# Normalisation and modulation before the FFNs and the second mixer: separate prompt and sample paths that write the high and low operand halves directly

A Trainium2 kernel in Tile, reviewed for correctness before it was run.

## The reference

~~~python
import jax, jax.numpy as jnp
from jax import lax
import numpy as np
D_MODEL = 1024
BATCH = 1
SEQ = 512
DEPTH = 2
DEC_BATCH = 8
DEC_SEQ = 8
PAST_LEN = 4096
PAGE_SIZE = 128
F32 = jnp.float32
EPS = 1e-6
N_EVEN = (DEPTH + 1) // 2
N_ODD = DEPTH // 2
D_FF = 2816
GLA_H = 4
GLA_DK = D_MODEL // 16
GLA_DV = D_MODEL // 8
GLA_LOWRANK = 16
GLA_TAU = 16.0
GLA_CHUNK = 64
GLA_QK_W = GLA_H * GLA_DK
GLA_V_W = GLA_H * GLA_DV
GMLP_G = 4
GMLP_DG = D_MODEL // 8
GMLP_W = GMLP_G * GMLP_DG
GMLP_CHUNK = 128
AB_SPLITS = (GLA_QK_W, 2 * GLA_QK_W, 2 * GLA_QK_W + GLA_V_W, 2 * GLA_QK_W + 2 * GLA_V_W,
             2 * GLA_QK_W + 2 * GLA_V_W + GLA_LOWRANK, 2 * GLA_QK_W + 2 * GLA_V_W + GLA_LOWRANK + GMLP_W)
AB_IN = 2 * GLA_QK_W + 2 * GLA_V_W + GLA_LOWRANK + 2 * GMLP_W
AB_MIX = GLA_V_W + GMLP_W
ML_INNER = 2 * D_MODEL
ML_H = 4
ML_DH = ML_INNER // ML_H
ML_CONV = 4
ML_BLOCK = 4
ML_NB = ML_INNER // ML_BLOCK
ML_CHUNK = 128
kernel_name = 'hybrid_gla_gmlp_mlstm_macaron_step'
def _rms_norm(x, g):
    xf = x.astype(F32)
    y = xf * lax.rsqrt(jnp.mean(xf * xf, axis=-1, keepdims=True) + EPS)
    return (y * g.astype(F32)).astype(x.dtype)
def _head_layer_norm(x, g):
    xf = x.astype(F32)
    mu = jnp.mean(xf, axis=-1, keepdims=True)
    xc = xf - mu
    var = jnp.mean(xc * xc, axis=-1, keepdims=True)
    return (xc * lax.rsqrt(var + EPS) * g.astype(F32)).astype(x.dtype)
def _modulate(x, shift, scale):
    return x * (1.0 + scale[:, None, :]) + shift[:, None, :]
def _swiglu(x, w_gate, w_up, w_down):
    return (jax.nn.silu(x @ w_gate) * (x @ w_up)) @ w_down
def _to_chunks(a, L):
    B, H, T = a.shape[:3]
    return jnp.moveaxis(a.reshape(B, H, T // L, L, *a.shape[3:]), 2, 0)
def _from_chunks(a):
    a = jnp.moveaxis(a, 0, 2)
    B, H, NC, L = a.shape[:4]
    return a.reshape(B, H, NC * L, *a.shape[4:])
def _gla_chunk(S, inp):
    q, k, v, log_a = inp
    L = q.shape[2]
    causal = jnp.tril(jnp.ones((L, L), dtype=bool))
    b = jnp.cumsum(log_a.astype(F32), axis=2)
    rel = jnp.where(causal[:, :, None], b[:, :, :, None, :] - b[:, :, None, :, :], -jnp.inf)
    scores = jnp.einsum('bhtd,bhsd,bhtsd->bhts', q, k, jnp.exp(rel))
    o = jnp.einsum('bhts,bhsv->bhtv', scores, v) + jnp.einsum('bhtd,bhdv->bhtv', q * jnp.exp(b), S)
    b_last = b[:, :, -1:, :]
    S_new = jnp.exp(b_last)[:, :, 0, :, None] * S + jnp.einsum('bhsd,bhsv->bhdv', k * jnp.exp(b_last - b), v)
    return S_new.astype(S.dtype), o
def _gla_scan(S, q, k, v, log_a):
    T = q.shape[2]
    L = GLA_CHUNK if T % GLA_CHUNK == 0 else T
    S, o = lax.scan(_gla_chunk, S, (_to_chunks(q, L), _to_chunks(k, L), _to_chunks(v, L), _to_chunks(log_a, L)))
    return S, _from_chunks(o)
def _spatial_gate(u, vb, ws, bs):
    B, T = vb.shape[:2]
    L = GMLP_CHUNK if T % GMLP_CHUNK == 0 else T
    w = jnp.tril(ws[:, :L, :L])
    vc = vb.reshape(B, T // L, L, GMLP_G, GMLP_DG)
    z = jnp.einsum('gts,bnsgc->bntgc', w, vc) + bs[:, :L].T[None, None, :, :, None]
    return u * z.reshape(B, T, GMLP_G, GMLP_DG)
def _ab_mixer(h, S, w_in, w_a2, b_a, g_norm, v_norm, ws, bs, w_out):
    B, T, _ = h.shape
    q, k, vg, g, a_lr, u, vb = jnp.split(h @ w_in, AB_SPLITS, axis=-1)
    log_a = jax.nn.log_sigmoid((a_lr @ w_a2 + b_a).astype(F32)) / GLA_TAU
    def heads(a, d):
        return a.reshape(B, T, GLA_H, d).transpose(0, 2, 1, 3)
    S_new, o = _gla_scan(S, heads(q, GLA_DK) * GLA_DK ** -0.5, heads(k, GLA_DK), heads(vg, GLA_DV), heads(log_a, GLA_DK))
    o = _rms_norm(o.transpose(0, 2, 1, 3).astype(h.dtype), g_norm).reshape(B, T, GLA_V_W) * jax.nn.silu(g)
    vb = _rms_norm(vb.reshape(B, T, GMLP_G, GMLP_DG), v_norm)
    yb = _spatial_gate(u.reshape(B, T, GMLP_G, GMLP_DG), vb, ws, bs).reshape(B, T, GMLP_W)
    out = jnp.concatenate([o, yb], axis=-1) @ w_out
    return out, S_new, vb.reshape(B, T, GMLP_W)
def _mlstm_chunk(carry, inp):
    C, n, m = carry
    q, k, v, ig, lf = inp
    L = q.shape[2]
    causal = jnp.tril(jnp.ones((L, L), dtype=bool))
    F = jnp.cumsum(lf.astype(F32), axis=-1)
    igf = ig.astype(F32)
    mf = m.astype(F32)
    log_d = jnp.where(causal, F[..., :, None] - F[..., None, :] + igf[..., None, :], -jnp.inf)
    log_inter = F + mf[..., None]
    m_t = jnp.maximum(log_inter, jnp.max(log_d, axis=-1))
    d = jnp.exp(log_d - m_t[..., None])
    w_inter = jnp.exp(log_inter - m_t)
    s = jnp.einsum('bhtd,bhsd->bhts', q, k) * d
    num = jnp.einsum('bhts,bhsv->bhtv', s, v) + w_inter[..., None] * jnp.einsum('bhvd,bhtd->bhtv', C, q)
    den = jnp.sum(s, axis=-1) + w_inter * jnp.einsum('bhd,bhtd->bht', n, q)
    h = num / jnp.maximum(jnp.abs(den), jnp.exp(-m_t))[..., None]
    m_new = m_t[..., -1]
    w_rows = jnp.exp(F[..., -1:] - F + igf - m_new[..., None])
    decay_prev = jnp.exp(F[..., -1] + mf - m_new)
    C_new = decay_prev[..., None, None] * C + jnp.einsum('bhsv,bhsd->bhvd', v * w_rows[..., None], k)
    n_new = decay_prev[..., None] * n + jnp.einsum('bhs,bhsd->bhd', w_rows, k)
    return (C_new.astype(C.dtype), n_new.astype(n.dtype), m_new.astype(m.dtype)), h
def _mlstm_scan(C, n, m, q, k, v, ig, lf):
    T = q.shape[2]
    L = ML_CHUNK if T % ML_CHUNK == 0 else T
    (C, n, m), h = lax.scan(_mlstm_chunk, (C, n, m),
                            (_to_chunks(q, L), _to_chunks(k, L), _to_chunks(v, L), _to_chunks(ig, L), _to_chunks(lf, L)))
    return C, n, m, _from_chunks(h)
def _blockdiag(x, w):
    B, T, _ = x.shape
    return jnp.einsum('btni,nio->btno', x.reshape(B, T, ML_NB, ML_BLOCK), w).reshape(B, T, ML_INNER)
def _mlstm_mixer(h, C, n, m, conv_buf, w_in, conv_w, conv_b, wq, wk, wv, w_gates, b_gates, g_norm, skip, w_out):
    B, T, _ = h.shape
    xm, z = jnp.split(h @ w_in, 2, axis=-1)
    x_ext = jnp.concatenate([conv_buf.astype(xm.dtype), xm], axis=1)
    new_buf = x_ext[:, T:]
    xc = jax.nn.silu(sum(x_ext[:, j:j + T] * conv_w[j] for j in range(ML_CONV)) + conv_b)
    q = _blockdiag(xc, wq)
    k = _blockdiag(xc, wk)
    v = _blockdiag(xm, wv)
    gates = (jnp.concatenate([q, k, v], axis=-1) @ w_gates + b_gates).astype(F32)
    ig = gates[..., :ML_H].transpose(0, 2, 1)
    lf = jax.nn.log_sigmoid(gates[..., ML_H:]).transpose(0, 2, 1)
    def heads(a):
        return a.reshape(B, T, ML_H, ML_DH).transpose(0, 2, 1, 3)
    C, n, m, hh = _mlstm_scan(C, n, m, heads(q), heads(k) * ML_DH ** -0.5, heads(v), ig, lf)
    hh = hh.transpose(0, 2, 1, 3).astype(h.dtype)
    hn = _head_layer_norm(hh, g_norm.reshape(ML_H, ML_DH)).reshape(B, T, ML_INNER)
    out = (hn + skip * xc) * jax.nn.silu(z)
    return out @ w_out, C, n, m, new_buf
def _trunk(x, c, gla_S, ml_C, ml_n, ml_m, ml_conv, W):
    s_out, v_out, c_out, n_out, m_out, conv_out = [], [], [], [], [], []
    cs = jax.nn.silu(c)
    for l in range(DEPTH):
        mod = cs @ W['ada_w'][l] + W['ada_b'][l]
        sh1, sc1, g1, sh2, sc2, g2, sh3, sc3, g3 = jnp.split(mod, 9, axis=-1)
        h = _modulate(_rms_norm(x, W['ffn_norm'][l, 0]), sh1, sc1)
        x = x + 0.5 * g1[:, None, :] * _swiglu(h, W['ffn_w_gate'][l, 0], W['ffn_w_up'][l, 0], W['ffn_w_down'][l, 0])
        h = _modulate(_rms_norm(x, W['mix_norm'][l]), sh2, sc2)
        if l % 2 == 0:
            e = l // 2
            mix, s_new, v_rows = _ab_mixer(h, gla_S[e], W['ab_w_in'][e], W['gla_w_a2'][e], W['gla_b_a'][e],
                                           W['gla_norm'][e], W['gmlp_norm'][e], W['gmlp_ws'][e], W['gmlp_bs'][e],
                                           W['ab_w_out'][e])
            s_out.append(s_new)
            v_out.append(v_rows)
        else:
            o = l // 2
            mix, C_new, n_new, m_new, buf_new = _mlstm_mixer(
                h, ml_C[o], ml_n[o], ml_m[o], ml_conv[o], W['ml_w_in'][o], W['ml_conv_w'][o], W['ml_conv_b'][o],
                W['ml_wq'][o], W['ml_wk'][o], W['ml_wv'][o], W['ml_w_gates'][o], W['ml_b_gates'][o],
                W['ml_norm'][o], W['ml_skip'][o], W['ml_w_out'][o])
            c_out.append(C_new)
            n_out.append(n_new)
            m_out.append(m_new)
            conv_out.append(buf_new)
        x = x + g2[:, None, :] * mix
        h = _modulate(_rms_norm(x, W['ffn_norm'][l, 1]), sh3, sc3)
        x = x + 0.5 * g3[:, None, :] * _swiglu(h, W['ffn_w_gate'][l, 1], W['ffn_w_up'][l, 1], W['ffn_w_down'][l, 1])
    shf, scf = jnp.split(cs @ W['final_ada_w'] + W['final_ada_b'], 2, axis=-1)
    y = _modulate(_rms_norm(x, W['final_norm']), shf, scf)
    return (y, jnp.stack(s_out), jnp.stack(v_out), jnp.stack(c_out), jnp.stack(n_out), jnp.stack(m_out),
            jnp.stack(conv_out))
def setup_inputs(seed: int = 0) -> dict:
    key = jax.random.key(seed)
    ks = iter(jax.random.split(key, 48))
    D = D_MODEL
    def nrm(shape, scale):
        return jax.random.normal(next(ks), shape, F32) * scale
    def gain(shape):
        return 1.0 + nrm(shape, 0.02)
    inp = {}
    inp['x_prompt'] = nrm((BATCH, SEQ, D), 1.0)
    inp['x_sample'] = nrm((DEC_BATCH, DEC_SEQ, D), 1.0)
    inp['c_prompt'] = nrm((BATCH, D), 1.0)
    inp['c_sample'] = nrm((DEC_BATCH, D), 1.0)
    inp['state_gla_S'] = nrm((N_EVEN, DEC_BATCH, GLA_H, GLA_DK, GLA_DV), GLA_DK ** -0.5)
    inp['state_mlstm_C'] = nrm((N_ODD, DEC_BATCH, ML_H, ML_DH, ML_DH), ML_DH ** -0.5)
    inp['state_mlstm_n'] = nrm((N_ODD, DEC_BATCH, ML_H, ML_DH), ML_DH ** -0.5)
    inp['state_mlstm_m'] = nrm((N_ODD, DEC_BATCH, ML_H), 1.0)
    inp['state_mlstm_conv'] = nrm((N_ODD, DEC_BATCH, ML_CONV - 1, ML_INNER), 1.0)
    inp['ada_w'] = nrm((DEPTH, D, 9 * D), 0.5 * D ** -0.5)
    inp['ada_b'] = nrm((DEPTH, 9 * D), 0.02)
    inp['ffn_norm'] = gain((DEPTH, 2, D))
    inp['ffn_w_gate'] = nrm((DEPTH, 2, D, D_FF), D ** -0.5)
    inp['ffn_w_up'] = nrm((DEPTH, 2, D, D_FF), D ** -0.5)
    inp['ffn_w_down'] = nrm((DEPTH, 2, D_FF, D), D_FF ** -0.5)
    inp['mix_norm'] = gain((DEPTH, D))
    inp['ab_w_in'] = nrm((N_EVEN, D, AB_IN), D ** -0.5)
    inp['gla_w_a2'] = nrm((N_EVEN, GLA_LOWRANK, GLA_QK_W), GLA_LOWRANK ** -0.5)
    inp['gla_b_a'] = nrm((N_EVEN, GLA_QK_W), 0.02)
    inp['gla_norm'] = gain((N_EVEN, GLA_DV))
    inp['gmlp_norm'] = gain((N_EVEN, GMLP_DG))
    inp['gmlp_ws'] = nrm((N_EVEN, GMLP_G, GMLP_CHUNK, GMLP_CHUNK), GMLP_CHUNK ** -0.5)
    inp['gmlp_bs'] = gain((N_EVEN, GMLP_G, GMLP_CHUNK))
    inp['ab_w_out'] = nrm((N_EVEN, AB_MIX, D), AB_MIX ** -0.5)
    inp['ml_w_in'] = nrm((N_ODD, D, 2 * ML_INNER), D ** -0.5)
    inp['ml_conv_w'] = nrm((N_ODD, ML_CONV, ML_INNER), ML_CONV ** -0.5)
    inp['ml_conv_b'] = nrm((N_ODD, ML_INNER), 0.02)
    inp['ml_wq'] = nrm((N_ODD, ML_NB, ML_BLOCK, ML_BLOCK), ML_BLOCK ** -0.5)
    inp['ml_wk'] = nrm((N_ODD, ML_NB, ML_BLOCK, ML_BLOCK), ML_BLOCK ** -0.5)
    inp['ml_wv'] = nrm((N_ODD, ML_NB, ML_BLOCK, ML_BLOCK), ML_BLOCK ** -0.5)
    inp['ml_w_gates'] = nrm((N_ODD, 3 * ML_INNER, 2 * ML_H), (3 * ML_INNER) ** -0.5)
    inp['ml_b_gates'] = jnp.concatenate(
        [nrm((N_ODD, ML_H), 0.1), jnp.linspace(3.0, 6.0, ML_H, dtype=F32)[None, :] + nrm((N_ODD, ML_H), 0.1)], axis=-1)
    inp['ml_norm'] = gain((N_ODD, ML_INNER))
    inp['ml_skip'] = gain((N_ODD, ML_INNER))
    inp['ml_w_out'] = nrm((N_ODD, ML_INNER, D), ML_INNER ** -0.5)
    inp['final_norm'] = gain((D,))
    inp['final_ada_w'] = nrm((D, 2 * D), 0.5 * D ** -0.5)
    inp['final_ada_b'] = nrm((2 * D,), 0.02)
    return inp
def reference(x_prompt, x_sample, c_prompt, c_sample, state_gla_S, state_mlstm_C, state_mlstm_n, state_mlstm_m,
              state_mlstm_conv, ada_w, ada_b, ffn_norm, ffn_w_gate, ffn_w_up, ffn_w_down, mix_norm, ab_w_in,
              gla_w_a2, gla_b_a, gla_norm, gmlp_norm, gmlp_ws, gmlp_bs, ab_w_out, ml_w_in, ml_conv_w, ml_conv_b,
              ml_wq, ml_wk, ml_wv, ml_w_gates, ml_b_gates, ml_norm, ml_skip, ml_w_out, final_norm, final_ada_w,
              final_ada_b):
    W = {'ada_w': ada_w, 'ada_b': ada_b, 'ffn_norm': ffn_norm, 'ffn_w_gate': ffn_w_gate, 'ffn_w_up': ffn_w_up,
         'ffn_w_down': ffn_w_down, 'mix_norm': mix_norm, 'ab_w_in': ab_w_in, 'gla_w_a2': gla_w_a2,
         'gla_b_a': gla_b_a, 'gla_norm': gla_norm, 'gmlp_norm': gmlp_norm, 'gmlp_ws': gmlp_ws,
         'gmlp_bs': gmlp_bs, 'ab_w_out': ab_w_out, 'ml_w_in': ml_w_in, 'ml_conv_w': ml_conv_w,
         'ml_conv_b': ml_conv_b, 'ml_wq': ml_wq, 'ml_wk': ml_wk, 'ml_wv': ml_wv, 'ml_w_gates': ml_w_gates,
         'ml_b_gates': ml_b_gates, 'ml_norm': ml_norm, 'ml_skip': ml_skip, 'ml_w_out': ml_w_out,
         'final_norm': final_norm, 'final_ada_w': final_ada_w, 'final_ada_b': final_ada_b}
    dt = x_prompt.dtype
    B = x_prompt.shape[0]
    z_gla = jnp.zeros((N_EVEN, B, GLA_H, GLA_DK, GLA_DV), dt)
    z_C = jnp.zeros((N_ODD, B, ML_H, ML_DH, ML_DH), dt)
    z_n = jnp.zeros((N_ODD, B, ML_H, ML_DH), dt)
    z_m = jnp.zeros((N_ODD, B, ML_H), dt)
    z_conv = jnp.zeros((N_ODD, B, ML_CONV - 1, ML_INNER), dt)
    y_p, s_p, _, c_p, n_p, m_p, cv_p = _trunk(x_prompt, c_prompt, z_gla, z_C, z_n, z_m, z_conv, W)
    y_s, s_s, v_s, c_s, n_s, m_s, cv_s = _trunk(x_sample, c_sample, state_gla_S, state_mlstm_C, state_mlstm_n,
                                                state_mlstm_m, state_mlstm_conv, W)
    return (y_p, y_s, s_p, s_s, v_s, c_p, c_s, n_p, n_s, m_p, m_s, cv_p, cv_s)
_first_inputs = setup_inputs
def setup_inputs(seed=0):
    import zlib
    import numpy as np
    out = dict(_first_inputs(seed))
    spreads = {}
    factors = {'ffn_norm': 8.0,
     'gla_b_a': 6.041,
     'gla_norm': 194.618,
     'gmlp_norm': 25.557,
     'gmlp_bs': 46.569,
     'ml_norm': 200.0,
     'ml_skip': 200.0,
     'final_norm': 7.46,
     'final_ada_b': 2.811}
    for name, (base, spread) in spreads.items():
        noise = np.random.default_rng([zlib.crc32(name.encode()), seed]).standard_normal(out[name].shape)
        drawn = base * np.exp(spread * noise) if base else spread * noise
        out[name] = __import__('jax').numpy.asarray(drawn.astype(out[name].dtype))
    for name, factor in factors.items():
        out[name] = (out[name] * factor).astype(out[name].dtype)
    return out
_narrow_inputs = setup_inputs
def setup_inputs(seed=0):
    out = dict(_narrow_inputs(seed))
    wider = {'gmlp_norm': 3.34, 'gmlp_bs': 5.16, 'ml_norm': 4.66, 'ml_skip': 7.03}
    for name, times in wider.items():
        mean = out[name].mean()
        out[name] = (mean + times * (out[name] - mean)).astype(out[name].dtype)
    return out
_drawn_inputs = setup_inputs
def setup_inputs(seed=0):
    import zlib
    import numpy as np
    out = dict(_drawn_inputs(seed))
    spreads = {}
    factors = {}
    for name, (base, spread) in spreads.items():
        noise = np.random.default_rng([zlib.crc32(name.encode()), seed]).standard_normal(out[name].shape)
        drawn = base * np.exp(spread * noise) if base else spread * noise
        out[name] = __import__('jax').numpy.asarray(drawn.astype(out[name].dtype))
    for name, factor in factors.items():
        out[name] = (out[name] * factor).astype(out[name].dtype)
    return out
~~~

## The kernel before

This version passed the check below.

Parts that the change does not touch are left out, as marked.

~~~python
from contextlib import ExitStack
import numpy as np
import concourse.bass as bass
import concourse.tile as tile
from concourse import mybir
F32 = mybir.dt.float32
F32R = mybir.dt.float32r
AF = mybir.ActivationFunctionType
ALU = mybir.AluOpType
AX = mybir.AxisListType
PSUM = bass.MemoryType.PSUM
P = 128
D = 1024
KD = 8
TP = 512
NS = 8
LS = 8
TS = NS * LS
T = TP + TS
HT = T // 2
KS = list(range(8))
NC = 1 + NS
FF = 2816
MH = 4
MB = 16
NF = FF // P
FGROUPS = [8, 7, 7]
EPS = 1e-6
# ... lines 29 to 80 left out
ML = {"cw": (16, 4), "cb": (16,), "gbi": (1,), "gbf": (1,), "m0": (8,), "gn": (16,), "skip": (16,), "nT": (4, 4, 8),
      "tri": (128,), "neg": (32,), "sel": (4,), "lok": (1,), "lov": (1,), "one": (1,)}
MW = {"wg": (3, 16, 4, 8), "wb": (3, 16, 4), "hist": (16, 8, 3), "seli": (128,), "self": (128,)}
# ... lines 84 to 94 left out
class Trunk:
    def __init__(self, ctx, tc, ins, outs):
        self.tc, self.nc, self.ins, self.outs = tc, tc.nc, ins, outs
        pool = lambda name, bufs=1, **kw: ctx.enter_context(tc.tile_pool(name=name, bufs=bufs, **kw))
# ... lines 99 to 105 left out
        self.x = c.tile([P, KD, T], F32, name="x")
        self.sh = c.tile([P, 7, KD, NC], F32, name="sh")
        self.am = c.tile([P, 7, KD, NC], F32, name="am")
        self.gm = c.tile([P, 6, KD, NC], F32, name="gm")
        self.adab = c.tile([P, 160], F32, name="adab")
        self.gn = c.tile([P, 7, KD], F32, name="gn")
        self.ones = c.tile([P, P], F32, name="ones")
        self.ident = c.tile([P, P], F32, name="ident")
        self.eps = c.tile([P, 1], F32, name="eps")
        self.cs = c.tile([P, KD, 32], F32, name="cs")
# ... lines 116 to 130 left out
    def w_load(self, upto):
        while self.n_load < min(upto, len(self.units)):
            off, n = self.units[self.n_load]
            t = self.wp.tile([P, 1024], F32, name="wraw", tag="wraw", bufs=3)
# ... lines 135 to 137 left out
    def w_split(self, upto):
        nc = self.nc
        while self.n_split < min(upto, len(self.pieces)):
# ... lines 141 to 143 left out
            hi = self.wp.tile([P, 512], F32R, name="whi", tag="whi", bufs=4)
            lo = self.wp.tile([P, 512], F32R, name="wlo", tag="wlo", bufs=4)
            nc.scalar.copy(hi[:, :n], raw)
            nc.vector.tensor_tensor(out=lo[:, :n], in0=raw, in1=hi[:, :n].bitcast(F32), op=ALU.subtract)
            self.split[self.n_split] = (hi, lo)
            self.n_split += 1
# ... lines 150 to 152 left out
    def piece(self):
# ... lines 154 to 156 left out
        return self.split.pop(i)
    def tile3(self, ps, wh, wl, xh, xl, start, stop):
        mm = self.nc.tensor.matmul
        c = self.cut
        parts = [(slice(512 - c, 512), slice(0, c)), (slice(512, 512 + T - c), slice(c, T))]
        for j, (w, xx) in enumerate(((wh, xh), (wh, xl), (wl, xh))):
            for o, t in parts[::-1] if self.there and j == 1 else parts:
                mm(ps[:w.shape[1], o], w, xx[:, t], start=start and j == 0, stop=stop and j == 2)
    def psum(self):
        return self.psd.tile([P, 1024], F32, name="psd", tag="psd")
    def cols(self, ps):
        return ps[:, 512 - self.cut:512 - self.cut + T]
    def dense_gen(self, xs, order, evac):
        ps = self.psum()
        n = len(order)
        for j in range(n):
            if j % 4 == 0:
                wh, wl = self.piece()
            c = slice(j % 4 * P, j % 4 * P + P)
            k = order[j]
            self.tile3(ps, wh[:, c], wl[:, c], xs[0][k], xs[1][k], j == 0, j == n - 1)
# ... lines 178 to 186 left out
    def pair_gen(self, xs, order):
        ps = [self.psum() for _ in range(2)]
        for j in range(len(order)):
            if j % 4 == 0:
                ws = [self.piece(), self.piece()]
            c = slice(j % 4 * P, j % 4 * P + P)
            for (wh, wl), p in zip(ws, ps):
                self.tile3(p, wh[:, c], wl[:, c], xs[0][order[j]], xs[1][order[j]], j == 0, j == len(order) - 1)
# ... lines 195 to 197 left out
    def ada_dma(self, upto):
        while self.ada_load < min(upto, 80):
            t = self.adap.tile([P, 2048], F32, name="adaw", tag="adaw")
# ... lines 201 to 203 left out
    def ada_gen(self):
        nc = self.nc
        for g in range(10):
            ps = self.psa.tile([P, 512], F32, name="psa", tag="psa")
# ... lines 208 to 215 left out
            sb = self.adas.tile([P, 512], F32, name="adasb", tag="adasb", bufs=1)
            nc.vector.tensor_copy(sb, ps)
            yield
            pt = self.psa.tile([P, 4, 4, 32], F32, name="psa", tag="psa")
# ... lines 220 to 222 left out
            mod = self.adas.tile([P, 16, NC], F32, name="mod", tag="mod", bufs=1)
            mv = mod.rearrange("p (j c) r -> p c j r", c=4)
            bv = self.adab[:, b0:b0 + 16].rearrange("p (j c) -> p c j", c=4)
            for cc in range(4):
                nc.vector.tensor_tensor(out=mv[:, cc], in0=pt[:, cc, :, :NC], in1=bv[:, cc].unsqueeze(2).to_broadcast([P, 4, NC]), op=ALU.add)
            for s in range(2):
                self.mod_post(g * 2 + s, mod[:, s * 8:s * 8 + 8, :])
            self.ada_done = g + 1
            yield
    def mod_post(self, blk, m):
# ... lines 233 to 235 left out
        if w % 3 == 0:
            nc.vector.tensor_copy(self.sh[:, s], m)
        elif w % 3 == 1:
            nc.vector.scalar_tensor_tensor(out=self.am[:, s], in0=m, scalar=1.0,
                                           in1=self.gn[:, s, :].unsqueeze(2).to_broadcast([P, KD, NC]), op0=ALU.add, op1=ALU.mult)
        else:
            nc.vector.tensor_scalar(out=self.gm[:, s], in0=m, scalar1=1.0 if w == 5 else 0.5, scalar2=None, op0=ALU.mult)
    def fill(self, n):
        for _ in range(n):
            if next(self.ada, 0) == 0:
                return
            self.ada_step += 1
    def fill_mm(self, n):
        while n and self.ada_step % 10 < 8:
            self.fill(1)
            n -= 1
    def ada_to(self, g):
        while self.ada_done < g:
            self.fill(1)
    def log_exp(self):
        self.nc.scalar.preload_act_table_set("natural_log_exp_and_others")
    def rsqrt(self, out, in_, scale, tmp):
        self.nc.scalar.activation(tmp, in_, AF.Ln, bias=self.eps[:tmp.shape[0]], scale=scale)
        self.nc.scalar.activation(out, tmp, AF.Exp, scale=-0.5)
    def sumsq(self, k, ss):
        nc = self.nc
        if k == 0:
            self.sqa = self.work.tile([P, T], F32, name="sqa", tag="sqa", bufs=1)
        sq = self.work.tile([P, T], F32, name="sq", tag="sq") if k else self.sqa
        nc.scalar.activation(sq, self.x[:, k, :], AF.Square)
        if 0 < k < KD - 1:
            nc.vector.tensor_tensor(out=self.sqa, in0=self.sqa, in1=sq, op=ALU.add)
        if k >= KD - 2:
            src = self.sqa if k == KD - 2 else sq
            for a in range(2):
                nc.tensor.matmul(ss[a][:, :HT], self.ones, src[:, a * HT:(a + 1) * HT], start=k == KD - 2, stop=k == KD - 1)
    def ps1(self):
        return self.psc.tile([P, 512], F32, name="psc", tag="psc")
    def ss_tiles(self):
        return [self.ps1() for _ in range(2)]
    def norm(self, s, ss, hook=None, mid=None):
        with self.tc.tile_pool(name=f"norm{s}", bufs=1, reuse_waits="tile") as pool:
            self.norm_in(pool, s, ss, hook, mid)
    def norm_in(self, pool, s, ss, hook, mid):
        nc = self.nc
        tt = nc.vector.tensor_tensor
        self.adas = pool
        rstd = self.rstd(pool, ss)
        am, sh = self.am[:, s], self.sh[:, s]
        bc = lambda v, k: v[:, k, 1:].unsqueeze(2).to_broadcast([P, NS, LS])
        def scaled(k):
            y = pool.tile([P, T], F32, name="yn", tag="yn", bufs=4)
            eng = nc.vector if k in (0, 1, 4) else nc.gpsimd
            eng.tensor_tensor(out=y, in0=self.x[:, k, :], in1=rstd, op=ALU.mult)
            return y
        def lo(k, y):
            tt(out=self.xl[:, k, :], in0=y, in1=self.xh[:, k, :].bitcast(F32), op=ALU.subtract)
        ys = [scaled(k) for k in range(3)]
        if mid is not None:
            mid()
        for k in range(KD):
            y = ys[k]
            ysm = y[:, TP:].rearrange("p (b t) -> p b t", b=NS)
            nc.scalar.activation(y[:, :TP], y[:, :TP], AF.Identity, bias=sh[:, k, 0:1], scale=am[:, k, 0:1])
            tt(out=ysm, in0=ysm, in1=bc(am, k), op=ALU.mult)
            tt(out=ysm, in0=ysm, in1=bc(sh, k), op=ALU.add)
            nc.scalar.copy(self.xh[:, k, :], y)
            if k:
                lo(k - 1, ys[k - 1])
            if hook is not None:
                hook(k, y)
            if k + 3 < KD:
                ys.append(scaled(k + 3))
        lo(KD - 1, ys[KD - 1])
    def rstd(self, pool, ss):
        rstd = pool.tile([P, T], F32, name="rstd")
        for a in range(2):
            self.nc.scalar.activation(rstd[:, a * HT:(a + 1) * HT], ss[a][:, :HT], AF.Ln, bias=self.eps, scale=1.0 / D)
        self.nc.scalar.activation(rstd, rstd, AF.Exp, scale=-0.5)
        return rstd
    def final(self, s, ss):
        nc = self.nc
        am, sh = self.am[:, s], self.sh[:, s]
        with self.phase("fin") as pool:
            y = pool.tile([P, KD, TP], F32, name="y")
            ys = pool.tile([P, KD, TS], F32, name="ys")
            rstd = self.rstd(pool, ss)
            sm = ys.rearrange("p k (b t) -> p k b t", b=NS)
            bc = lambda v: v[:, :, 1:].unsqueeze(3).to_broadcast([P, KD, NS, LS])
            gt = nc.gpsimd.tensor_tensor
            gt(out=ys, in0=self.x[:, :, TP:], in1=rstd[:, TP:].unsqueeze(1).to_broadcast([P, KD, TS]), op=ALU.mult)
            gt(out=sm, in0=sm, in1=bc(am), op=ALU.mult)
            gt(out=sm, in0=sm, in1=bc(sh), op=ALU.add)
            for k in range(KD):
                nc.vector.tensor_tensor(out=y[:, k], in0=self.x[:, k, :TP], in1=rstd[:, :TP], op=ALU.mult)
                nc.scalar.activation(y[:, k], y[:, k], AF.Identity, bias=sh[:, k, 0:1], scale=am[:, k, 0:1])
                nc.sync.dma_start(self.outs["yp"][k], y[:, k])
                if k == 4:
                    nc.sync.dma_start(self.outs["ys"], ys)
    def hilo(self, y, hi, lo):
        self.nc.scalar.copy(hi, y)
        self.nc.vector.tensor_tensor(out=lo, in0=y, in1=hi.bitcast(F32), op=ALU.subtract)
    def x_add(self, m, ps, g):
        nc = self.nc
        x = self.x[:, m, :]
        xp = x[:, :TP]
        nc.vector.scalar_tensor_tensor(out=xp, in0=ps[:, :TP], scalar=g[:, m, 0:1], in1=xp, op0=ALU.mult, op1=ALU.add)
        t = self.work.tile([P, TS], F32, name="xs", tag="xs")
        nc.vector.tensor_tensor(out=t.rearrange("p (b t) -> p b t", b=NS), in0=ps[:, TP:].rearrange("p (b t) -> p b t", b=NS),
                                in1=g[:, m, 1:].unsqueeze(2).to_broadcast([P, NS, LS]), op=ALU.mult)
        nc.vector.tensor_tensor(out=x[:, TP:], in0=x[:, TP:], in1=t, op=ALU.add)
    def ada_pool(self, ctx, name, bufs, stop):
        self.adap = ctx.enter_context(self.tc.tile_pool(name=name, bufs=bufs, reuse_waits="tile"))
        self.adas = self.adap
        self.ada_ahead, self.ada_stop = bufs - 1, stop
    def first_norm(self, ss):
        self.norm(0, ss, hook=lambda k, y: self.w_split(4 if k else 0), mid=self.first_rows)
    def first_rows(self):
        self.fill(1)
        self.w_split(2)
# ... lines 356 to 360 left out
    def ffn(self, l, i, ss, fills, gap):
# ... lines 362 to 364 left out
        if s:
            self.norm(s, ss, mid=self.split_next)
        else:
            self.first_norm(ss)
        with ExitStack() as ctx:
# ... lines 370 to 374 left out
            for gi, n in enumerate(FGROUPS):
                hh = [hp.tile([P, T], F32R, name=f"hh{j}", tag=f"hh{j}") for j in range(n)]
                hl = [hp.tile([P, T], F32R, name=f"hl{j}", tag=f"hl{j}") for j in range(n)]
                self.there = gi == 0 or left > 0
                for j in range(n):
                    if gi == 0 and j == 0:
                        pg, pu = self.dense_pair(xs, KS)
                        if self.ada_step % 10 == 8:
# ... lines 383 to 387 left out
                    sg = hp.tile([P, T], F32, name="sg", tag="sg", bufs=2)
# ... lines 389 to 394 left out
                    h = hp.tile([P, T], F32, name="h", tag="h", bufs=2)
# ... lines 396 to 406 left out
                for m in range(KD):
                    ps = self.dense((hh, hl), range(n))
                    if last and m:
                        self.sumsq(m - 1, ss)
                    self.x_add(m, ps, self.gm[:, s])
                    if last and not fills:
                        self.ada_dma(min(self.ada_load + 1, self.ada_stop))
                f0 += n
# ... lines 415 to 417 left out
    def xk(self):
        return [self.xh[:, k, :] for k in range(KD)], [self.xl[:, k, :] for k in range(KD)]
    def finish(self, ss):
        self.fill_mm(1)
        self.sumsq(KD - 1, ss)
        self.fill_mm(7)
    def pump(self, n):
        while n and self.queue:
            try:
                next(self.queue[0])
# ... lines 428 to 430 left out
    def pump_until(self, ready):
        while not ready():
            self.pump(1)
    def drive(self, gen):
        for n in gen:
            self.pump(n or 0)
    def tokens(self, i):
        return slice(i * P, min((i + 1) * P, T))
    def rows_gen(self, evac):
        mm = self.nc.tensor.matmul
        acc = [self.psd.tile([P, 2, 512], F32, name="psd", tag="psd") for _ in range(2)]
        ps = [acc[i // 2][:, i % 2, :] for i in range(4)] + [self.ps1()[:TS]]
        for k in range(KD):
            wh, wl = self.piece()
            for j, (w, xx) in enumerate(((wh, self.xh), (wh, self.xl), (wl, self.xh))):
                for i in range(5):
                    mm(ps[i], xx[:, k, self.tokens(i)], w, start=k == 0 and j == 0, stop=k == KD - 1 and j == 2)
                if k < KD - 1 or j < 2:
                    yield
# ... lines 450 to 452 left out
    def mixer0(self, ss):
# ... lines 454 to 457 left out
        with ExitStack() as ctx:
            pool = lambda name: self.tc.tile_pool(name=name, bufs=1, reuse_waits="tile")
            c = ctx.enter_context(pool("m0c"))
            z = c.tile([P, 4, T], F32, name="z")
            lh = c.tile([P, 5, 256], F32R, name="lh")
            ll = c.tile([P, 5, 256], F32R, name="ll")
            vr = c.tile([P, 9, P], F32R, name="vr")
            vrs = c.tile([TS, 5, TS], F32R, name="vrs")
            v = c.tile([P, 5, 512], F32, name="v")
            qk = c.tile([P, 2, 2, T], F32, name="qk")
            sg = c.tile([P, 4, T], F32, name="sg")
            def ev_v(i, ps):
                (nc.scalar.copy if i % 2 else nc.vector.tensor_copy)(v[:ps.shape[0], i], ps)
            def ev_q(b, w):
                def evac(ps):
                    act(qk[:, b, w], ps, AF.Copy, scale=1.0 if w else 0.125)
                    done.add((b, w))
                return evac
# ... lines 476 to 483 left out
            o = c.tile([P, 4, T], F32, name="o")
# ... lines 485 to 490 left out
            pair = self.pair_gen(xs, [4, 5, 6, 7, 0, 1, 2, 3])
            def split(src, k0, n):
                for k in range(n):
                    self.hilo(src[:, k], xs[0][k0 + k], xs[1][k0 + k])
                yield
            def proj(n):
# ... lines 497 to 500 left out
            def core(w2):
                qm = w2.tile([P, NS, 2, LS], F32, name="qm")
# ... lines 503 to 510 left out
            with pool("m0g") as w2:
# ... lines 512 to 514 left out
                for _ in self.gla_post(o, sg, gln, (2, 3)):
                    next(rest, None)
                for k in range(2, 4):
                    self.hilo(o[:, k], xs[0][k], xs[1][k])
        with ExitStack() as ctx:
            ctx.enter_context(self.phase("m0s")).tile([P, 6, T], F32, name="spare")
# ... lines 521 to 524 left out
    def gla_gates(self, w2, ss, z, lh, ll, vr, vrs, sg):
# ... lines 526 to 537 left out
        vb = w2.tile([P, 5, 512], F32, name="vb")
        def ev_vb(i, ps):
            (nc.scalar.copy if i % 2 else nc.vector.tensor_copy)(vb[:ps.shape[0], i], ps)
        rows = self.rows_gen(ev_vb)
        def hook(k, y):
            for a in range(2):
                mm(pal[a][32 * (k % 4):32 * (k % 4) + 32, :HT], self.walr[:, k, :], y[:, a * HT:(a + 1) * HT], start=k < 4, stop=k >= 4)
            if k:
                for _ in range(3):
                    next(rows)
        self.norm(1, ss, hook)
        al = w2.tile([P, T], F32, name="al")
        for a in range(2):
            nc.scalar.copy(al[:, a * HT:(a + 1) * HT], pal[a][:, :HT])
        for _ in rows:
            pass
# ... lines 554 to 563 left out
        s4 = w2.tile([P, 5, 4], F32, name="s4")
        r4 = w2.tile([P, 5, 4], F32, name="r4")
# ... lines 566 to 568 left out
        for i in range(5):
# ... lines 570 to 572 left out
            la = w2.tile([P, 256], F32, name="la", tag="la", bufs=2)
            az = w2.tile([P, 256], F32, name="az", tag="az", bufs=2)
            sq = self.work.tile([P, T], F32, name="sq", tag="sq")[:n, :512]
# ... lines 576 to 578 left out
            act(az[:n], la[:n], AF.Abs)
            act(az[:n], az[:n], AF.Exp, scale=-1.0)
            act(az[:n], az[:n], AF.Ln, bias=1.0)
            nc.vector.scalar_tensor_tensor(out=la[:n], in0=la[:n], scalar=0.0, in1=az[:n], op0=ALU.min, op1=ALU.subtract)
            nc.scalar.copy(lh[:n, i], la[:n])
            tt(out=ll[:n, i], in0=la[:n], in1=lh[:n, i].bitcast(F32), op=ALU.subtract)
            yield 4
        self.rsqrt(r4, s4, 1.0 / P, r4)
        yield 4
        def gate(i):
# ... lines 589 to 594 left out
            else:
                for g in range(4):
                    tt(out=z[:, g, TP:].rearrange("p (b t) -> p b t", b=NS), in0=pz[:, g, :TS].rearrange("p (b t) -> p b t", b=NS),
                       in1=bs[:, g, :LS].unsqueeze(1).to_broadcast([P, NS, LS]), op=ALU.add)
        for i in range(5):
            n = rows_n(i)
            vi = g4(vb[:n, i])
            tt(out=vi, in0=vi, in1=r4[:n, i].unsqueeze(2).to_broadcast([n, 4, P]), op=ALU.mult)
            nc.gpsimd.tensor_tensor(out=vi, in0=vi, in1=vn[:n].unsqueeze(1).to_broadcast([n, 4, P]), op=ALU.mult)
            if i == 4:
                nc.scalar.dma_start(self.outs["gv"], vb[:n, i])
# ... lines 606 to 610 left out
    def gla_post(self, o, sg, gln, heads):
        nc = self.nc
        tt, act, mm = nc.vector.tensor_tensor, nc.scalar.activation, nc.tensor.matmul
        sqs = [self.work.tile([P, T], F32, name="sq", tag="sq") for _ in heads]
# ... lines 615 to 617 left out
        for h, sq in zip(heads, sqs):
# ... lines 619 to 621 left out
            for a in range(2):
                act(sq[:, a * HT:(a + 1) * HT], ps[a][:, :HT], AF.Ln, bias=self.eps, scale=1.0 / P)
            act(sq, sq, AF.Exp, scale=-0.5)
            nc.vector.scalar_tensor_tensor(out=o[:, h], in0=o[:, h], scalar=gln, in1=sg[:, h], op0=ALU.mult, op1=ALU.mult)
            tt(out=o[:, h], in0=o[:, h], in1=sq, op=ALU.mult)
# ... lines 627 to 638 left out
    def load(self, pool, name, shape, dtype=F32, eng=None):
        t = pool.tile(shape, dtype, name=name)
        (eng or self.nc.sync).dma_start(t, self.ins[name])
        return t
    def gla(self, c, w2, lh, ll, vr, vrs, masks, bmask, qk, v, o, qm, ready, half):
        nc = self.nc
        tt, act, mm = nc.vector.tensor_tensor, nc.scalar.activation, nc.tensor.matmul
        sts = [c.tile([P, P], F32, name=f"glst{b}") for b in range(2)]
        combos = [(i, b) for b in range(2) for i in (4, 0, 1, 2, 3)]
        def state(b):
            s0 = w2.tile([P, NS, P], F32, name="s0", tag="s0")
            nc.sync.dma_start(s0, self.ins["glaS"][b])
            return s0
        def expo(i, b):
            n, nl = (P, 9) if i < 4 else (TS, 5)
            vv = (vr if i < 4 else vrs).rearrange("s l t -> s (l t)")
            e = w2.tile([P, 9, P], F32, name="e", tag="e")
# ... lines 656 to 664 left out
            ke = w2.tile([P, 8, P], F32, name="ke", tag="ke", bufs=2)
            qe = w2.tile([P, 8, P], F32, name="qe", tag="qe", bufs=2)
            tt(out=ke[:, :nl - 1, :n], in0=e[:, 1:nl], in1=qk[:, b, 1, tok].unsqueeze(1).to_broadcast([P, nl - 1, n]), op=ALU.mult)
            nc.gpsimd.tensor_tensor(out=qe[:, :nl - 1, :n], in0=e[:, :nl - 1], in1=qk[:, b, 0, tok].unsqueeze(1).to_broadcast([P, nl - 1, n]), op=ALU.mult)
            d = w2.tile([P, NS], F32, name="dec", tag="dec", bufs=3)
            if i < 4:
# ... lines 671 to 674 left out
        def scores(i, b, hh, ke, qe):
            n, lv = (P, range(7)) if i < 4 else (TS, range(4, 7))
            rows = slice(64 * hh, 64 * hh + 64)
            ps = [self.ps1().rearrange("p (l t) -> p l t", l=4) for _ in range((len(lv) + 4) // 4)]
            at = lambda j: ps[j // 4][:n, j % 4, :n]
# ... lines 680 to 683 left out
            s = w2.tile([P, P], F32, name="sc", tag="sc", bufs=4)
# ... lines 685 to 690 left out
        def out(i, b, s0, sc, ke, qe, dec):
            st = sts[b]
            n, nl = (P, 7) if i < 4 else (TS, 3)
            rows = [slice(64 * hh, 64 * hh + 64) for hh in range(2)]
            if i == 4:
                for hh in range(2):
# ... lines 697 to 703 left out
                for hh in range(2):
                    nc.scalar.copy(o[:, 2 * b + hh, TP:].rearrange("p (b t) -> p b t", b=NS), po[:, :, hh])
                yield 1
            else:
                for hh in range(2):
# ... lines 709 to 711 left out
                    if i:
                        mm(po[:, :n], st[rows[hh]], qe[rows[hh], 0, :n], start=False, stop=True)
                    nc.scalar.copy(o[:, h, self.tokens(i)], po[:, :n])
            pk = self.ps1()
            nc.tensor.transpose(pk[:n, :P], ke[:, nl, :n], self.ident)
            kt = w2.tile([P, P], F32, name="kt", tag="kt", bufs=2)
            nc.scalar.copy(kt[:n], pk[:n, :P])
            yield 1
            if i < 4:
# ... lines 721 to 730 left out
                return
            tt(out=s0, in0=s0, in1=dec.unsqueeze(2).to_broadcast([P, NS, P]), op=ALU.mult)
            pd = self.ss_tiles()
            for hh in range(2):
                h = 2 * b + hh
                for x in range(2):
                    vm = w2.tile([TS, 512], F32, name="vm", tag="vm", bufs=2)
                    nc.gpsimd.tensor_tensor(out=vm.rearrange("p (b v) -> p b v", b=4), in0=v[:TS, i, h * P:(h + 1) * P].unsqueeze(1).to_broadcast([TS, 4, P]),
                                            in1=bmask[:, 4 * x:4 * x + 4].unsqueeze(2).to_broadcast([TS, 4, P]), op=ALU.mult)
                    yield 1
                    mm(pd[x][64 * hh:64 * hh + 64, :], kt[:TS, 64 * hh:64 * hh + 64], vm, start=True, stop=True)
# ... lines 742 to 765 left out
    def start(self):
        nc = self.nc
        ins = self.ins
        ct = self.work.tile([P, T], F32, name="sq", tag="sq")[:, :KD * NC].rearrange("p (k r) -> p k r", k=KD)
# ... lines 770 to 775 left out
        with ExitStack() as ctx:
            ctx.enter_context(self.phase("spare0")).tile([P, 6, T], F32, name="spare")
# ... lines 778 to 790 left out
    def phase(self, name):
        return self.tc.tile_pool(name=name, bufs=1, reuse_waits="tile")
    def operands(self, ctx, name):
        pool = ctx.enter_context(self.phase(name))
        self.xh = pool.tile([P, KD, T], F32R, name="xh")
        self.xl = pool.tile([P, KD, T], F32R, name="xl")
        return pool
    def mixer1(self, ss):
        nc = self.nc
        with ExitStack() as ctx:
# ... lines 801 to 803 left out
            self.rq = r.tile([P, TP], F32, name="rq")
            self.qm = r.tile([P, 200], F32, name="qm")
            self.ca = r.tile([P, 6, 4], F32, name="ca")
            self.em = r.tile([P, 6, 4], F32, name="em")
            self.wc = r.tile([P, 4, 4], F32, name="wc")
            self.wr = r.tile([P, 4, 64], F32, name="wr")
            self.ds = r.tile([P, 4, 2, 32], F32, name="ds")
            self.wd = r.tile([P, 4, 72], F32, name="wd")
            self.np_ = r.tile([P, MH, 4], F32, name="np")
            self.ns = r.tile([P, MH, 4, NS], F32, name="ns")
# ... lines 814 to 819 left out
            with ExitStack() as c1:
                pool = self.operands(c1, "xb")
                self.mlw = cut(self.load(pool, "mlw", [P, size(MW)], eng=nc.gpsimd), MW)
                self.norm(4, ss, mid=self.split_next)
                self.ml_in(c1.enter_context(self.phase("m1a")))
            with self.phase("m1x") as xp:
                hz = xp.tile([P, 4, 2, T], F32R, name="hz")
# ... lines 827 to 830 left out
                with ExitStack() as c2:
                    c2.enter_context(self.phase("spare1")).tile([P, 3, T], F32, name="spare")
# ... lines 833 to 845 left out
    def ml_in(self, w1):
        nc, ml = self.nc, self.ml
        tt, act, mm = nc.vector.tensor_tensor, nc.scalar.activation, nc.tensor.matmul
        stt = nc.vector.scalar_tensor_tensor
        gp = nc.gpsimd
        sm = lambda t: t.rearrange("p (b t) -> p b t", b=NS)
        mw = self.mlw
        wg = w1.tile([P, 2, MB, 32], F32, name="wg")
        wt = w1.tile([P, MB, 8], F32, name="wt")
        gp.memset(wg, 0.0)
        def gate_weights(dst, mat):
            for o in range(4):
                d = wg[:, dst, :, :8]
                first = o == 0 and mat != 1
                t = d if first else wt
                gp.tensor_tensor(out=t, in0=mw["wg"][:, mat, :, o, :], in1=mw["wb"][:, mat, :, o].unsqueeze(2).to_broadcast([P, MB, 8]), op=ALU.mult)
                if not first:
                    gp.tensor_tensor(out=d, in0=d, in1=t, op=ALU.add)
        for dst, mat in ((0, 0), (0, 1), (1, 2)):
            gate_weights(dst, mat)
        self.adas = w1
        xck = w1.tile([P, MB, T], F32, name="xck")
        xms_ = w1.tile([P, MB, TS], F32, name="xms")
        cvo = w1.tile([P, MB, 27], F32, name="cvo")
# ... lines 870 to 872 left out
        def xm_block(f, ps):
            xm = w1.tile([P, T], F32, name="xm", tag="xm", bufs=4)
# ... lines 875 to 879 left out
            y = w1.tile([P, T], F32, name="cy", tag="cy", bufs=2)
            cw = ml["cw"][:, f]
            nc.vector.tensor_scalar(out=y[:, :TP], in0=xm[:, :TP], scalar1=cw[:, 3:4], scalar2=None, op0=ALU.mult)
            for j in range(1, 4):
                stt(out=y[:, j:TP], in0=xm[:, :TP - j], scalar=cw[:, 3 - j:4 - j], in1=y[:, j:TP], op0=ALU.mult, op1=ALU.add)
            ext = w1.tile([P, NS, 11], F32, name="ext", tag="ext", bufs=2)
            gp.tensor_copy(ext[:, :, :3], mw["hist"][:, f])
            gp.tensor_copy(ext[:, :, 3:], sm(xm[:, TP:]))
            ys = sm(y[:, TP:])
            gp.tensor_scalar(out=ys, in0=ext[:, :, 3:], scalar1=cw[:, 3:4], scalar2=None, op0=ALU.mult)
            for j in range(1, 4):
                stt(out=ys, in0=ext[:, :, 3 - j:11 - j], scalar=cw[:, 3 - j:4 - j], in1=ys, op0=ALU.mult, op1=ALU.add)
            conv.append((f, y))
            gp.tensor_copy(cvo[:, f, :3], xm[:, TP - 3:TP])
            gp.tensor_copy(cvo[:, f, 3:].rearrange("p (b t) -> p b t", b=NS), ext[:, :, 8:])
            gp.tensor_copy(xms_[:, f], xm[:, TP:])
        def silu():
            f, y = conv.pop()
            act(xck[:, f], y, AF.Silu, bias=ml["cb"][:, f:f + 1])
            nc.scalar.dma_start(self.sx[f, :, 1], xck[:, f, :TP])
        def gates(f):
# ... lines 901 to 905 left out
        for f in range(MB):
# ... lines 907 to 911 left out
            ps = pair[f] if f < 2 else self.dense(xs, KS)
            if f >= 3 and f % 2:
                gates(f - 3)
            xm_block(f, ps)
# ... lines 916 to 919 left out
        for f in range(MB):
# ... lines 921 to 923 left out
            zs = w1.tile([P, T], F32, name="zs", tag="cy", bufs=2)
            act(zs, ps, AF.Silu)
            zp = w1.tile([P, 2, T], F32, name="zp", tag="zp", bufs=2)
            nc.vector.tensor_scalar(out=zp[:, 0], in0=zs, scalar1=ml["gn"][:, f:f + 1], scalar2=None, op0=ALU.mult)
            stt(out=zp[:, 1], in0=xck[:, f], scalar=ml["skip"][:, f:f + 1], in1=zs, op0=ALU.mult, op1=ALU.mult)
            h, k = divmod(f, 4)
            for a in range(2):
# ... lines 931 to 938 left out
    def ml_rows(self, w, pg):
# ... lines 940 to 943 left out
        row = lambda name: w.tile([P, T], F32, name=name, tag="xm", bufs=4)
# ... lines 945 to 947 left out
        ones, brk = [self.work.tile([P, T], F32, name="sq", tag="sq") for _ in range(2)]
# ... lines 949 to 953 left out
        ig, f, lf = row("ig"), row("fg"), row("lf")
        for dst, sel, bias in ((f, "self", "gbf"), (ig, "seli", "gbi")):
            ps = self.ss_tiles()
            for a in range(2):
                mm(ps[a][:, :HT], self.mlw[sel], gs[:, a * HT:(a + 1) * HT], start=True, stop=True)
                ts(out=dst[:, a * HT:(a + 1) * HT], in0=ps[a][:, :HT], scalar1=ml[bias], scalar2=None, op0=ALU.add)
            yield
        act(lf, f, AF.Abs)
        self.log_exp()
        act(lf, lf, AF.Exp, scale=-1.0)
        act(lf, lf, AF.Ln, bias=1.0)
        yield
        nc.vector.scalar_tensor_tensor(out=lf, in0=f, scalar=0.0, in1=lf, op0=ALU.min, op1=ALU.subtract)
        F, a, M = f, ig, gs
        nc.vector.tensor_tensor_scan(F, ones, lf, 0.0, ALU.mult, ALU.add)
        tt(out=a, in0=ig, in1=F, op=ALU.subtract)
        yield
        nc.vector.tensor_tensor_scan(M, brk, a, 0.0, ALU.add, ALU.max)
        tt(out=sm(M[:, TP:]), in0=sm(M[:, TP:]), in1=ml["m0"].unsqueeze(2).to_broadcast([P, NS, LS]), op=ALU.max)
        m = lf
        tt(out=m, in0=F, in1=M, op=ALU.add)
        yield
        mo = w.tile([P, 9], F32, name="mo")
        cp(mo[:, :1], m[:, TP - 1:TP])
        cp(mo[:, 1:], m[:, TP + LS - 1::LS])
        nc.sync.dma_start(self.outs["m"], mo[:4])
        q = lambda g: slice(32 * g, 32 * g + 32)
        rq = self.rq
        cp(rq[q(0)], a[q(0), :TP])
        ts(out=rq[q(1)], in0=M[q(1), :TP], scalar1=-1.0, scalar2=None, op0=ALU.mult)
        ts(out=rq[q(2)], in0=m[q(2), :TP], scalar1=-1.0, scalar2=None, op0=ALU.mult)
        ts(out=rq[q(3)], in0=a[q(3), :TP], scalar1=M[q(3), TP - 1:TP], scalar2=None, op0=ALU.subtract)
        yield
        qm = self.qm
        tt(out=sm(qm[:, :64]), in0=ml["m0"].unsqueeze(2).to_broadcast([P, NS, LS]), in1=sm(M[:, TP:]), op=ALU.subtract)
        cp(qm[:, 64:72], qm[:, LS - 1:64:LS])
        ts(out=qm[:, 72:136], in0=M[:, TP:], scalar1=-1.0, scalar2=None, op0=ALU.mult)
        tt(out=sm(qm[:, 136:]), in0=sm(a[:, TP:]), in1=M[:, TP + LS - 1::LS].unsqueeze(2).to_broadcast([P, NS, LS]), op=ALU.subtract)
        rs = w.tile([P, NS, 4, LS], F32, name="rs")
        nc.gpsimd.memset(rs, 0.0)
        rep = lambda t, g, n: sm(t[q(g), TP:]).unsqueeze(2).to_broadcast([32, NS, n, LS])
        cp(rs[q(0)], rep(a, 0, 4))
        ts(out=rs[q(2), :, 0], in0=sm(m[q(2), TP:]), scalar1=-1.0, scalar2=None, op0=ALU.mult)
        yield
        rsf = rs.rearrange("p b r t -> p (b r t)")
# ... lines 999 to 1004 left out
        for ps, i0, n in ((p0, 0, 4), (p1, 4, 2)):
            pv = ps.rearrange("p (i c) -> p i c", i=4)[:, :n]
            cp(self.ca[:, i0:i0 + n], pv[:, :, 0:4])
            act(self.em[:, i0:i0 + n], pv[:, :, 64:68], AF.Exp, scale=2.0)
            if i0 == 0:
                act(self.wc, pv[:, :, 96:100], AF.Exp)
        yield
        p0, p1, p2 = *self.ss_tiles(), self.ps1()
        for h in range(MH):
            sel = self.ident[:, h:h + 1].to_broadcast([P, P])
            mm(p0[:, h * 72:h * 72 + 72], sel, qm[:, :72], start=True, stop=True)
            mm(p1[:, h * 64:h * 64 + 64], sel, qm[:, 72:136], start=True, stop=True)
# ... lines 1017 to 1026 left out
    def sample_load(self, h):
        self.bd = self.bp.tile([P, 4, 3, P], F32, name="bd", tag="bd")
        self.sxt = self.bp.tile([P, 4, 2, TS], F32, name="sxt", tag="sxt")
        self.nc.sync.dma_start(self.sxt, self.sxs[:, 4 * h:4 * h + 4])
        self.nc.sync.dma_start(self.bd, self.ins["bd"][h])
    def block_load(self, upto):
        while self.n_bx < min(upto, MB):
            bx = self.bp.tile([P, 2, TP], F32, name="bx", tag="bx", bufs=2)
# ... lines 1035 to 1037 left out
    def c_load(self, upto):
        while self.n_cu < min(upto, 32):
            t = self.pp.tile([P, 4, 512], F32, name="cu", tag="cu", bufs=4)
# ... lines 1041 to 1043 left out
    def ml_heads(self, p, hz):
# ... lines 1045 to 1049 left out
        t = lambda name, shape, dt=F32: p.tile(shape, dt, name=name)
# ... lines 1051 to 1090 left out
    def t512(self):
        return self.pp.tile([P, 512], F32, name="t512", tag="t512", bufs=2)
    def ml_sample(self, h):
# ... lines 1094 to 1100 left out
        pk, pv = [self.psd.tile([P, 2, 512], F32, name="psd", tag="psd") for _ in range(2)]
# ... lines 1102 to 1138 left out
        w = self.work.tile([P, T], F32, name="sqa", tag="sqa", bufs=1)[:, :2 * TS].rearrange("p (a n) -> p a n", a=2)
# ... lines 1140 to 1158 left out
    def ml_den(self, pd, em):
        n = pd.shape[1]
        den = self.pp.tile([P, 8], F32, name="den", tag="den", bufs=3)
# ... lines 1162 to 1165 left out
    def ml_head(self, h):
# ... lines 1167 to 1178 left out
        for j in range(4):
            f = 4 * h + j
            bx, bd = self.bx.pop(f), self.bd
            pq = self.psd.tile([P, 2, 512], F32, name="psd", tag="psd")
# ... lines 1183 to 1245 left out
    def ml_norm(self, pn, d2):
        nc = self.nc
        col = self.pp.tile([P, 16], F32, name="col", tag="col", bufs=4)
# ... lines 1249 to 1255 left out
        hn = self.work.tile([P, T], F32, name="sq", tag="sq")[:, :512]
        nc.scalar.activation(hn, pn, AF.Identity, bias=col[:, 11:12], scale=col[:, 9:10])
        return hn
    def z_load(self, h, t):
        z = self.pp.tile([P, 4, 2, P], F32, name="zt", tag="zt", bufs=2)
# ... lines 1261 to 1280 left out
    def ml_units(self, h, den):
# ... lines 1282 to 1284 left out
        for x in range(2):
            pa = self.psa.tile([P, 512], F32, name="psa", tag="psa")
            mm(pa, flat(self.pst[:, x]), self.vc[:, x], start=True, stop=False)
            for dt in range(4):
# ... lines 1289 to 1294 left out
                for g2 in range(2):
                    pu = self.psd.tile([P, 2, 512], F32, name="psd", tag="psd")
# ... lines 1297 to 1309 left out
    def ml_state(self, h):
# ... lines 1311 to 1315 left out
        for g in range(4):
# ... lines 1317 to 1329 left out
            cs = self.t512() if g < 3 else self.work.tile([P, T], F32, name="sqa", tag="sqa", bufs=1)[:, :512]
# ... lines 1331 to 1347 left out
_OUTS = {"yp": (KD, P, TP), "ys": (P, KD, TS), "gv": (TS, 512), "Sp": (2, P, P), "Ss": (2, P, NS, P), "Cp": (MH, 4, P, 512), "Cs": (32, P, 4, 512),
# ... lines 1349 to 1452 left out
def kernel(**inputs):
# ... lines 1454 to 1457 left out
    ins = {n: nc.dram_tensor(n, v.shape, mybir.dt.from_np(v.dtype), kind="ExternalInput").ap() for n, v in arrays.items()}
    outs = {n: nc.dram_tensor(n, s, F32, kind="ExternalOutput").ap() for n, s in _OUTS.items()}
# ... lines 1460 to 1464 left out
~~~

## The change

The change shortens the serial chain from the row statistics to the first matmul operands. The 64 sample columns are handled for several k-blocks at once in a small staging tile. The first norm, whose modulation vectors only become ready inside `mid`, keeps a variant that applies scale and shift late.

~~~diff
--- before.py
+++ after.py
@@ -281,8 +281,10 @@
         tt = nc.vector.tensor_tensor
         self.adas = pool
         rstd = self.rstd(pool, ss)
         am, sh = self.am[:, s], self.sh[:, s]
+        if s != 1:
+            return self.norm_split(pool, rstd, am, sh, hook, mid)
         bc = lambda v, k: v[:, k, 1:].unsqueeze(2).to_broadcast([P, NS, LS])
         def scaled(k):
             y = pool.tile([P, T], F32, name="yn", tag="yn", bufs=4)
             eng = nc.vector if k in (0, 1, 4) else nc.gpsimd
@@ -306,8 +308,59 @@
                 hook(k, y)
             if k + 3 < KD:
                 ys.append(scaled(k + 3))
         lo(KD - 1, ys[KD - 1])
+    def norm_split(self, pool, rstd, am, sh, hook, mid):
+        nc = self.nc
+        tt, stt = nc.vector.tensor_tensor, nc.vector.scalar_tensor_tensor
+        ys = {}
+        small = pool.tile([P, KD, TS], F32, name="ysm")
+        late = mid == self.first_rows
+        def scaled(k):
+            y = ys[k] = pool.tile([P, T], F32, name="yn", tag="yn", bufs=4)[:, :TP]
+            if late:
+                tt(out=y, in0=self.x[:, k, :TP], in1=rstd[:, :TP], op=ALU.mult)
+            else:
+                stt(out=y, in0=self.x[:, k, :TP], scalar=am[:, k, 0:1], in1=rstd[:, :TP], op0=ALU.mult, op1=ALU.mult)
+        def sample(k0, k1):
+            k = slice(k0, k1)
+            n = k1 - k0
+            y = small[:, k]
+            yb = y.rearrange("p k (b t) -> p k b t", b=NS)
+            bc = lambda v: v[:, k, 1:].unsqueeze(3).to_broadcast([P, n, NS, LS])
+            tt(out=y, in0=self.x[:, k, TP:], in1=rstd[:, TP:].unsqueeze(1).to_broadcast([P, n, TS]), op=ALU.mult)
+            tt(out=yb, in0=yb, in1=bc(am), op=ALU.mult)
+            tt(out=yb, in0=yb, in1=bc(sh), op=ALU.add)
+            nc.scalar.copy(self.xh[:, k, TP:], y)
+            tt(out=self.xl[:, k, TP:], in0=y, in1=self.xh[:, k, TP:].bitcast(F32), op=ALU.subtract)
+        def high(k):
+            nc.scalar.activation(self.xh[:, k, :TP], ys[k], AF.Identity, bias=sh[:, k, 0:1], scale=am[:, k, 0:1] if late else 1.0)
+        def low(k):
+            if late:
+                stt(out=ys[k], in0=ys[k], scalar=am[:, k, 0:1], in1=sh[:, k, 0:1].to_broadcast([P, TP]), op0=ALU.mult, op1=ALU.add)
+                tt(out=self.xl[:, k, :TP], in0=ys[k], in1=self.xh[:, k, :TP].bitcast(F32), op=ALU.subtract)
+            else:
+                stt(out=self.xl[:, k, :TP], in0=ys[k], scalar=sh[:, k, 0:1], in1=self.xh[:, k, :TP].bitcast(F32), op0=ALU.add, op1=ALU.subtract)
+        if late:
+            for k in range(3):
+                scaled(k)
+            mid()
+            sample(0, 2)
+        else:
+            scaled(0)
+            sample(0, 2)
+            scaled(1)
+        for k in range(KD):
+            high(k)
+            if not late and k == 0:
+                mid()
+            if k + 2 < KD and k + 2 not in ys:
+                scaled(k + 2)
+            low(k)
+            if k == 0:
+                sample(2, KD)
+            if hook is not None:
+                hook(k, None)
     def rstd(self, pool, ss):
         rstd = pool.tile([P, T], F32, name="rstd")
         for a in range(2):
             self.nc.scalar.activation(rstd[:, a * HT:(a + 1) * HT], ss[a][:, :HT], AF.Ln, bias=self.eps, scale=1.0 / D)
~~~

## The check

The check is the build for the chip, then a run in the instruction-level simulator with its race detector on. The run must end, and the outputs must be finite and agree with the reference within bounds. The ways it can end:

A. it passes
B. a data race: two accesses to the same memory (SBUF, PSUM or DRAM) that nothing orders, a PSUM bank conflict among them
C. a semaphore race: a wait that different increments can meet, or an increment or clear that is not ordered with a wait and can change what the wait sees
D. deadlock or hang: instructions wait on each other for ever, whether the build finds the cycle, the simulator stops, or the run times out
E. NaN or inf turns up in an output or on the way
F. wrong values: finite, but they differ from the reference by more than the check allows
G. a read of memory that was never written or still holds another tile's data, or an access out of bounds
H. the build refuses the kernel: no space, an operand or instruction that the hardware rules do not allow, or a check of the builder such as low-precision accumulation
I. the chip stops the program with an error

## The review, before the run

**Availability of modulation.** This is the riskiest ordering. The non-late path reads `am` in `scaled(0)` and both `am` and `sh` in `sample(0, 2)`, all before `mid()`. The old code read them only after `mid()`.
- For s = 0, `mid` is `first_rows`, which advances the ada generator. There `late` is true, because bound methods of one object compare equal. The three `scaled` calls then use only `x` and `rstd`, and `am`/`sh` are first read after `mid()`.
- For s = 2, 3, 4 and 5, `mid` is `split_next`. Its body is not shown, but its name and the separate `if self.ada_step % 10 == 8` in `ffn` suggest that it splits weights and does not finish a modulation group. This is the place that deserves the least trust.

**Callers.** `hook(k, None)` would break a hook that reads `y`. The only such hook shown is in `gla_gates`, with s = 1, and that norm stays on the old path. The `first_norm` lambda ignores `y`. `mid()` is called without a None test, but every visible caller with s != 1 passes one.

**Slots of `yn`.** There are four.
- Late path: k = 0, 1, 2 are filled first, then `scaled(3)` comes in trip 1 and `scaled(4)` in trip 2. Tile 4 needs the slot of tile 0, whose last reader `low(0)` was issued in trip 0.
- Other path: tiles 0 and 1 come first, `scaled(2)` in trip 0, and `scaled(4)` in trip 2, again after `low(0)`.
- The last one is `scaled(7)` in trip 5. First writes follow k order, so no slot cycle appears.

**Coverage.** `high` and `low` write columns 0..511 of `xh` and `xl` for k = 0..7. `sample(0, 2)` and `sample(2, KD)` write columns 512..575 for all eight blocks. Columns 512 and up of a `yn` tile are never written, but `ys[k]` is the `[:, :TP]` view, so they are never read. `small` is fully written, block by block, before each read.

**Ordering across engines.** In the late `low`, VectorE overwrites `ys[k]` in place after ScalarE read it in `high(k)`. Tile records that write-after-read, and the following subtract reads the new value. `xh` has two ScalarE writers on disjoint columns, and VectorE reads each part after its writer. The `rstd` helper still reads the same PSUM statistics; no bank is used differently.

**Space.** `ysm` adds 8·64·4 = 2048 bytes per partition. With `rstd` (2304) and four `yn` (9216) the pool is 13568 bytes. The first norm adds `adasb` (2048) and `mod` (576), giving 16192. The pool closes before `hp`, whose `hh`/`hl`/`sg`/`h` take 46080 bytes, or before `m1a`, whose `xck` alone takes 36864. A failure needs a hidden large pool open only during a norm.

**Shapes and operands.** `small[:, k]` with a slice is `[P, n, 64]`. The modulation broadcast is `[P, n, 8, 8]`, the same three free dimensions as in `final`. `sh[:, k, 0:1].to_broadcast([P, TP])` is a stride-0 input like the one already used in `mod_post`. All SBUF inputs start at partition 0, so the Trainium skill's page "VectorE: DVE Perf Modes" on inputs in different quadrants raises no concern.

**Numerics.** The non-late path computes x·am·rstd, then `xh` = round(y + sh) and `xl` = (y + sh) − `xh`. That is the same split with multiplications reordered. In the late path ScalarE applies scale and bias as one fused multiply-add (the Trainium skill, "ScalarE: Activation LUTs"), while VectorE recomputes the affine itself. `xl` subtracts the `xh` actually stored, so `xh` + `xl` tracks VectorE's value up to the rounding of `xl`. Both halves are written by producers with F32R outputs, as before.

**Weight splitting.** The hook still asks for `w_split(4 if k else 0)`, and `mid` still runs once. `whi`/`wlo` demand is unchanged: at most four pieces ahead in the first norm.

Chances: A 88%, B 1%, C 1%, D 3%, E 1%, F 2%, G 1%, H 3%, I 0%.

Forecast: A.

## The result

The version passed the check. It also gave the right result on a Trainium2 chip.

## An earlier try

An earlier version of this change read memory that it had not written, or went out of bounds:

~~~text
RuntimeError: Attempt to read data for sbuf tensor am_75 (id: 8) accessed memory that's uninitialized
~~~

From that version to this one:

~~~diff
--- before.py
+++ after.py
@@ -308,19 +308,19 @@
                 hook(k, y)
             if k + 3 < KD:
                 ys.append(scaled(k + 3))
         lo(KD - 1, ys[KD - 1])
     def norm_split(self, pool, rstd, am, sh, hook, mid):
         nc = self.nc
         tt, stt = nc.vector.tensor_tensor, nc.vector.scalar_tensor_tensor
         ys = {}
         small = pool.tile([P, KD, TS], F32, name="ysm")
-        late = mid is self.first_rows if mid is not None else False
+        late = mid == self.first_rows
         def scaled(k):
             y = ys[k] = pool.tile([P, T], F32, name="yn", tag="yn", bufs=4)[:, :TP]
             if late:
                 tt(out=y, in0=self.x[:, k, :TP], in1=rstd[:, :TP], op=ALU.mult)
             else:
                 stt(out=y, in0=self.x[:, k, :TP], scalar=am[:, k, 0:1], in1=rstd[:, :TP], op0=ALU.mult, op1=ALU.mult)
         def sample(k0, k1):
             k = slice(k0, k1)
             n = k1 - k0
~~~

## Which parts matter

Each of these was run through the same check:

- the change without its part at lines 285 to 285 (from `bc = lambda v, k: v[:, k, 1:].unsqueeze(2).to_broadcast([P, NS, LS])`) of the kernel before: passed the check

## Why

**What decides it: how `late` is computed.** In the first norm, `mid` is `self.first_rows`, which advances the ada generator. That generator writes `self.am` and `self.sh` through `mod_post`. The non-late path of `norm_split` reads `am` in `scaled(0)`, in code order before `mid()`. The late path first reads `am` and `sh` in `sample(0, 2)`, placed after `mid()`. Tile derives its ordering from the order in which the code issues accesses, so a read issued before the write gets no wait on it.

The earlier try differs by one line. It had `late = mid is self.first_rows if mid is not None else False`. Each `self.first_rows` lookup makes a new bound-method object, so `is` gives False even for the same method of the same object. The first norm therefore took the non-late path, and the run stopped on `sbuf tensor am_75` as uninitialized. With `late = mid == self.first_rows` the comparison is True for equal bound methods, and the run passes.

The line gives the same value for every other `mid`, so the failing read belongs to the first norm's path. The message does not name the instruction. In code order the first read of `am` there is the `stt` in `scaled(0)`.

**The other norms.** For s = 2 to 5 the non-late path also reads `am` and `sh` ahead of `mid()`. The pass shows that these slots were written by then. Much of the code that decides when those ada groups finish is left out, so the margin cannot be counted.

**The hook.** `hook(k, None)` is safe because the hook in `gla_gates`, which slices `y`, belongs to s = 1, and `if s != 1:` keeps that norm on the old path. Without that test, that norm, which passes no `mid`, would fail while the kernel is being built: at the untested call `mid()` in trip 0, before `hook(0, None)`, where slicing None would fail too (not run).

**Unwritten columns.** A `yn` tile is T = 576 wide, but only 512 columns are written. `ys[k]` holds the `[:, :TP]` view, so columns 512 to 575 are never read. The sample columns of `xh` and `xl` come from `sample(0, 2)` and `sample(2, KD)`, which together cover all eight blocks. Reading the full tile would touch unwritten bytes (not run).

**Slots of `yn`.** There are four. On both paths `scaled(4)` is issued in trip k = 2, after `low(0)` in trip 0 has issued the last read of tile 0. The last one, `scaled(7)`, is issued in trip 5, after `low(3)`, the last user of its slot, in trip 3.

**High and low halves.** In each trip `high(k)` comes before `low(k)`. ScalarE therefore reads `ys[k]` before VectorE overwrites it in place on the late path, and `xh` is written before the subtraction reads it. Calling `low(k)` first would read `xh` before its write (not run). The low half subtracts the stored `xh`, so a rounding difference between ScalarE's affine and VectorE's lands in `xl` rather than being lost.

**The run with a part left out.** Dropping the two inserted dispatch lines passed. `norm_split` is then never called and every norm uses the old path, so this only shows that the old path still stands. It does not test the new arithmetic.

**Not settled.** The size of the numerical error and the free SBUF at its tightest point are not printed; the passes show only that both are within limits.

## On a chip

This version also gave the right result on a Trainium2 chip, so the rounding of the ScalarE and VectorE halves held there as well. Neither result gives a time, so whether the shorter norm chain saves any is open; this rests on the stated chip result, and nothing shown supports a speed claim.

## The review in hindsight

The forecast was right, and the deciding step was "There `late` is true, because bound methods of one object compare equal", together with the observation that `am` and `sh` are then first read after `mid()`. The earlier try shows that this was the hinge: with `is` in place of `==`, the read of `am` came before its write.

The review named the early reads of s = 2 to 5 as deserving the least trust. It closed them partly by the name `split_next`, whose body is left out; the pass shows that the slots read ahead of `mid()` were written by then, not what `split_next` does. It said that equality makes `late` true, but did not spell out that an identity test would have made it false. That contrast is what makes the line fragile.

## What to carry to other kernels

When a change moves reads ahead of a callback, list what the callback writes and check that every path which runs before it stays off those buffers. When a flag selects that path by comparing bound methods, use `==`: `is` is False between two separate lookups of the same method on the same object, and here that test made the earlier try read unwritten memory. Check the flag's value for each caller, not only the code behind each branch.
